# A change to a kernel

A Trainium2 kernel in raw Bass. Each change is traced through the code before it is run; then its result is given, and at the end why.

## The inputs

From the reference program:

~~~python
D_MODEL = 2048
BATCH = 1
SEQ = 512
DEPTH = 1
DEC_BATCH = 8
DEC_SEQ = 4
PAST_LEN = 2048
PAGE_SIZE = 128
MIX_WIDTH = D_MODEL
MLA_WIDTH = MIX_WIDTH // 2
CMLP_WIDTH = MIX_WIDTH - MLA_WIDTH
V_HEAD = 128
MLA_HEADS = MLA_WIDTH // V_HEAD
QK_NOPE = 128
QK_ROPE = 64
Q_RANK = 512
KV_RANK = 256
CHUNK = 128
CMLP_GW = 128
CMLP_GROUPS = CMLP_WIDTH // CMLP_GW
D_IN = Q_RANK + KV_RANK + QK_ROPE + 2 * CMLP_WIDTH
MEM_LEN = 256
MEM_HEADS = 4
MEM_HD = 128
MEM_INNER = MEM_HEADS * MEM_HD
D_FF = 4 * D_MODEL
Q_BLOCK = 128
ROPE_THETA = 10000.0
EPS = 1e-6
MLA_SCALE = (QK_NOPE + QK_ROPE) ** -0.5
kernel_name = 'hymba_mla_chunkmlp_decoder_step'
~~~

The reference program's inputs, by name, type and shape:

~~~text
x_prompt: float32 [1, 512, 2048]
x_sample: float32 [8, 4, 2048]
cache_kv_latent: float32 [1, 160, 128, 256]
cache_k_rope: float32 [1, 160, 128, 64]
cache_mem_k: float32 [1, 8, 256, 4, 128]
cache_mem_v: float32 [1, 8, 256, 4, 128]
page_table: int32 [8, 16]
mem_prompt: float32 [1, 256, 2048]
norm_mix_g: float32 [1, 2048]
w_in: float32 [1, 2048, 2880]
q_norm_g: float32 [1, 512]
w_q_up: float32 [1, 512, 1536]
kv_norm_g: float32 [1, 256]
w_uk: float32 [1, 256, 8, 128]
w_uv: float32 [1, 256, 8, 128]
v_norm_g: float32 [1, 1024]
w_spatial: float32 [1, 8, 128, 128]
b_spatial: float32 [1, 8, 128]
attn_out_g: float32 [1, 1024]
cmlp_out_g: float32 [1, 1024]
w_out: float32 [1, 2048, 2048]
norm_mem_g: float32 [1, 2048]
mem_in_g: float32 [1, 2048]
w_mem_q: float32 [1, 2048, 512]
w_mem_k: float32 [1, 2048, 512]
w_mem_v: float32 [1, 2048, 512]
w_mem_o: float32 [1, 512, 2048]
norm_ffn_g: float32 [1, 2048]
w_ffn_up: float32 [1, 2048, 8192]
w_ffn_down: float32 [1, 8192, 2048]
final_norm_g: float32 [2048]
~~~

## The kernel

This version passes the check below. Parts that the changes do not touch are left out, as marked.

~~~python
from contextlib import ExitStack
import concourse.bass as bass
from concourse import mybir
F32 = mybir.dt.float32
F32R = mybir.dt.float32r
I32 = mybir.dt.int32
ALU = mybir.AluOpType
ACT = mybir.ActivationFunctionType
AX = mybir.AxisListType.X
P = 128
D = 2048
KD = D // P
NP, NB, TS = 512, 8, 4
NS = NB * TS
TOK = NP + NS
HALF = TOK // 2
HEADS, ROPE, RT = 8, 64, 2
PAST, PAGE = 2048, 128
PAGES = PAST // PAGE
QUART = PAGES // 4
# ... lines 21 to 29 left out
Z_Q, Z_KV, Z_PE, Z_V, Z_U, Z_TILES = 0, 4, 6, 7, 15, 23
# ... lines 31 to 73 left out
C_ID, C_ONE, C_COS, C_SIN = 0, 128, 256, 256 + TOK
C_CAUSAL = C_SIN + TOK
C_TRIL = C_CAUSAL + 128
C_BLOCK = C_TRIL + 128
C_NEW = C_BLOCK + NS
C_STACK = C_NEW + NB * NS
C_GROUP = C_STACK + 128
N_CONST = C_GROUP + 4
class Chain:
    def __init__(self, eng, sem):
        self.eng, self.sem, self.n, self.loop = eng, sem, 0, None
    def __call__(self, ins):
        ins.then_inc(self.sem, 1)
        self.n += 1
        self.eng.wait_ge(self.sem, self.n if self.loop is None else self.loop + self.n)
# ... lines 89 to 94 left out
def trunk(nc, w_stream, x_t, mem_t, gains, consts, w_sp_t, w_sp_4, b_sp, w_uk_t, w_uv_p, pool_t, pool_n,
          pages, mem_k_t, mem_v_p, y_t, kv_t, pe_t, mk_t, mv_p, cv_t, x_keep, h_keep, h_sums):
    with ExitStack() as ctx:
        ctx.enter_context(nc.sbuf_tensor("arena", [P, 53200], F32))
        ARENA = 16512
        at_end = [ARENA]
        def place(name, shape, dt, at):
            size = 4
            for s in shape[1:]:
                size *= s
            assert at % 32 == 0 and at + size <= 229344, (name, at, size)
            return nc.alloc_sbuf_tensor_at(name, shape, dt, offset=at)
# ... lines 107 to 117 left out
        C = fixed("consts_sb", [P, N_CONST])
        G = fixed("gains_sb", [P, N_GAINS])
        ACCA = place("head_square_sum", [P, TOK], F32, ARENA + 13312)
        S_AT = at_end[0]
        RX = fixed("rstd_x", [P, TOK])
        TMP_AT = at_end[0]
        TMP = [fixed(f"square{s}", [P, TOK]) for s in range(2)]
        ACC_AT = at_end[0]
        ACC = fixed("square_sum", [P, TOK])
        S = place("sample_probs", [P, 512], F32, S_AT)
# ... lines 128 to 131 left out
        KS = fixed("latent_sample", [P, RT, NS])
        PES = fixed("k_rope_sample", [P, NS])
# ... lines 134 to 139 left out
        HM, HN, HS, HR = HM2[:, 0:4], HN2[:, 0:4], HS2[:, 0:4], HR2[:, 0:4]
        QA = fixed("q_abs_batch", [P, RT, NS])
        QR = fixed("q_rope_batch", [P, NS])
        SNW = place("new_scores", [NS, NS], F32, S_AT + 2048)
        PNW = place("new_probs", [NS, NS], F32, S_AT + 2176)
        SMX = fixed("sample_part_max", [P, 2])
        SMQ = fixed("sample_quarter_max", [P, 1])
        SMB = fixed("sample_quarter_spread", [P, 4])
        SM = fixed("sample_max", [P, 1])
        SB = fixed("sample_bias", [P, 1])
        SS = fixed("sample_sum", [P, 2])
# ... lines 151 to 160 left out
        TB = at_end[0]
        T = TOK * 4
        XG = place("xg", [P, 2, KD, TOK], F32R, TB)
        Z = place("z", [P, Z_TILES, TOK], F32, TB + 32 * T)
        X = place("x", [P, KD, TOK], F32, TB + 32 * T)
        MR = place("mem_raw", [P, KD, MEM], F32, TB + 55 * T)
        WT = place("w_spatial_sb", [P, 8, 128], F32, TB + 136064)
        W4 = place("w_spatial4_sb", [NS, 8, NS], F32, TB + 140160)
        BS = place("b_spatial_sb", [P, 8, 128], F32, TB + 141184)
        MKO = place("mem_k_out", [P, MH, MEM], F32, TB + 67 * T)
        MVO = place("mem_v_out", [P, MB, 512], F32, TB + 149888)
        RB = place("rstd_b", [P, TOK], F32, TB + 71 * T)
# ... lines 173 to 179 stand in the diff
        KK = place("k_heads", [P, HEADS, NP], F32, TB + 63552)
        VV = place("v_heads", [P, 4, 1024], F32, TB + 79936)
        PR = place("probs", [P, 1280], F32, TB + 96320)
# ... lines 183 to 189 stand in the diff
        PTH = []
        off = 45056
        for kb, w in enumerate((512, 384, 256, 256)):
            PTH.append(place(f"probs_t{kb}", [P, 2, w], F32R, TB + off))
            off += 8 * w
        PST = place("sample_probs_t", [P, QUART, 4 * NS], F32, TB + 56320)
        SO = place("sample_latent_rows", [P, RT * 128], F32, ARENA + 12288)
        WUK = place("w_uk_sb", [P, HEADS, 256], F32, TB + 55 * T)
# ... lines 198 to 260 left out
        SQX = {o: place(f"out_squares{o}", [P, 2, TOK], F32, TB + at * T) for o, at in ((3, 55), (4, 57), (5, 59), (6, 62))}
        TERM_BANK = (4, 5, 6, 0, 1, 2, 3)
        SPREAD = (NS + TS) * NB
        QMK = place("mem_q_spread", [P, MH, SPREAD], F32, S_AT)
        PMK = [place("mem_probs_spread", [P, MH, SPREAD], F32, S_AT + 4608), QMK]
        MS = place("mem_sample_probs", [P, MEM], F32, TB + 133632)
        MOR = place("mem_sample_rows", [P, 128], F32, QAS_AT + 512)
# ... lines 268 to 276 stand in the diff
        ld_x = [sem(f"loaded_x{c}") for c in range(4)]
        ld_w = [sem(f"loaded_unit_slot{s}") for s in range(4)]
        ld_kt = [sem(f"loaded_page_cols{q}") for q in range(4)]
        ld_nat = sem("loaded_page_rows")
        w_hi, w_lo, w_used = sem("unit_hi"), sem("unit_lo"), sem("unit_used")
# ... lines 282 to 289 left out
        pj_hi, pj_lo = sem("proj_hi"), sem("proj_lo")
# ... lines 291 to 294 left out
        stg_q, stg_k, stg_v, sc, nb, ex, pn = [
            sem(n) for n in ("head_q_staged head_k_staged head_v_staged head_scored head_bias_ready head_exp "
                             "head_probs_ready").split()]
        qk_hi, v_hi = sem("head_qk_hi"), sem("head_v_hi")
        pt, pt_hi, pt_lo, pv, h_out = [sem(n) for n in "probs_t probs_t_hi probs_t_lo head_valued head_out".split()]
        qst, kt_used, s_loc, s_top, sn, s_bias, sex, s_t, pst, pvs, s_rows, s_cols, ol = [
# ... lines 301 to 341 left out
        def _(sp):
# ... lines 343 to 390 left out
            def store_hidden(j):
                sp.wait_ge(h_sq, j + 1)
                sp.dma_start(h_keep[:, bass.ds(j * 2, 2), :], HO[:, :, :]).then_inc(st_h, 16)
            def store_sums(j):
                sp.wait_ge(h_sum, j + 1)
                sp.dma_start(h_sums[:, bass.ds(j * 4, 4), :], HSB[:, :, :]).then_inc(st_s, 16)
# ... lines 397 to 494 left out
        def _(act):
# ... lines 496 to 499 left out
            act.dma_start(C[:, :], consts).then_inc(ld_c, 16)
# ... lines 501 to 505 left out
            def hi(n):
# ... lines 507 to 509 left out
                nc.scalar.copy(HL[n % 2][:, 0, :, :], RAW[:, n % 4, :, :]).then_inc(w_hi, 1)
            def hi_loop(i, k, first, per=4):
# ... lines 512 to 514 left out
                nc.scalar.copy(HL[n % 2][:, 0, :, :], RAW[:, n % 4, :, :]).then_inc(w_hi, 1)
            def square(name, k, src, w=TOK):
                if k == 0:
# ... lines 518 to 520 left out
                    nc.scalar.activation(ACC[:, 0:w], src, ACT.Square).then_inc(sq, 1)
# ... lines 522 to 526 left out
                nc.scalar.activation(TMP[k % 2][:, 0:w], src, ACT.Square).then_inc(sq, 1)
# ... lines 528 to 542 left out
            for k in range(KD):
                act.wait_ge(ld_x[k // 4], 16)
                nc.scalar.activation(XG[:, 0, k, :], X[:, k, :], ACT.Copy, scale=G[:, k:k + 1]).then_inc(xg_hi, 1)
# ... lines 546 to 565 left out
            def gelus(first, n):
                for k in range(first, first + n):
                    act.wait_ge(t_out, Z_V + k + 1)
                    nc.scalar.activation(Z[:, Z_V + k, :], Z[:, Z_V + k, :], ACT.Gelu_apprx_tanh).then_inc(gelu, 1)
            def squares(name, first, n, at):
                for k in range(first, first + n):
                    act.wait_ge(t_out, at + k + 1)
# ... lines 573 to 602 left out
            act.dma_start(kv_t, Z[:, Z_KV:Z_KV + RT, :]).then_inc(st_out, 16)
            act.dma_start(pe_t, Z[0:ROPE, Z_PE, :]).then_inc(st_out, 16)
            for n in range(42, 48):
                hi(n)
            for k in range(KD):
                act.wait_ge(m_scaled, 16)
                act.wait_ge(w_used, U_MEMK)
                nc.scalar.copy(MHL[:, 0, k, :], MR[:, k, :]).then_inc(m_hi, 1)
            hi(48)
            def proj_hi(dst, src, ready, value):
                act.wait_ge(ready, value)
                nc.scalar.copy(dst, src).then_inc(pj_hi, 1)
# ... lines 615 to 627 left out
            act.dma_start(cv_t, Z[:, Z_V:Z_V + 8, NP:TOK]).then_inc(st_out, 16)
# ... lines 629 to 646 left out
            act.dma_start(WUV[:, :, :], w_uv_p).then_inc(ld_uv, 16)
            hi(72)
            hi(73)
            act.wait_ge(c_n, 8)
            def head_exp(h):
# ... lines 652 to 658 stand in the diff
            def sample_exp(b):
                act.wait_ge(s_bias, b + 1)
                nc.scalar.activation(S[:, :], PSUM[:, 4, :], ACT.Exp, bias=SB[:, :], scale=MLA_SCALE,
                                     accum_out=SS[:, 0:1])
# ... lines 663 to 693 stand in the diff
            stage_hi(1, 0, 1)
            with act.Fori(0, HEADS // 2 - 1) as i:
                attend_turn(i, 0, 2)
                attend_turn(i, 1, 2)
            attend_turn(HEADS // 2 - 1, 0, 1)
            attend_turn(HEADS // 2 - 1, 1, 0)
            for k in range(8):
# ... lines 701 to 703 left out
                nc.scalar.copy(XG[:, 0, k, :], Z[:, Z_U + k, :]).then_inc(a_hi, 1)
# ... lines 705 to 708 left out
            for k in range(8):
                act.wait_ge(a_n, k + 1)
                nc.scalar.copy(XG[:, 0, 8 + k, :], Q[:, k, :]).then_inc(a_hi, 1)
# ... lines 712 to 721 left out
            def split_hi(name, first):
                for k in range(KD):
                    act.wait_ge(w_used, first)
# ... lines 725 to 729 left out
            nc.scalar.copy(KMH[:, 0, :, :], KMR[:, :, :]).then_inc(kmh, 1)
            hi(106)
            nc.scalar.copy(VMH[:, 0, :, :], VMR[:, :, :]).then_inc(kmh, 1)
# ... lines 733 to 736 left out
            def mem_q_hi(h):
# ... lines 738 to 740 left out
                nc.scalar.copy(QMH[h % 2][:, 0, :], QM[:, h, 0:NP]).then_inc(qmh, 1)
# ... lines 742 to 756 left out
            def prompt_probs_hi(h):
                for mb in range(MB):
                    act.wait_ge(mpt, 2 * h + mb + 1)
                    nc.scalar.copy(PTM[:, 0, mb, :], PSUM[:, 4 + mb, :]).then_inc(mpth, 1)
# ... lines 761 to 776 left out
            for k in range(MH):
                act.wait_ge(mo, k + 1)
                nc.scalar.copy(OMH[:, 0, k, 0:NP], QM[:, k, 0:NP]).then_inc(oh, 1)
            act.wait_ge(ms_q, 1)
            nc.scalar.copy(OMH[:, 0, :, NP:TOK], QM[:, :, NP:TOK]).then_inc(oh, 1)
            def x3_square(k):
# ... lines 783 to 786 left out
                nc.scalar.activation(dst[:, :], X[:, k, :], ACT.Square).then_inc(x3_sq, 1)
# ... lines 788 to 817 left out
            def x_last_hi(i):
                act.wait_ge(z_sum, i + 1)
                nc.scalar.copy(x_term(i, 4, 0), x_last_raw(i)).then_inc(z_hi, 1)
            def up_blocks_hi(j, r):
                act.wait_ge(ld_u[r % 4], (j + (r // 4 + 1)) * 16)
                act.wait_ge(w_used, j * 4 + (U_SEVEN + r - 1))
                nc.scalar.copy(HLA[r % 2][:, 0, :, :], UW[:, r % 4, 2:8, :]).then_inc(u_hi, 1)
            def up_sums_hi(j, r):
                s = r % 2
                act.wait_ge(u_sum, j * 4 + (r + 1))
                nc.scalar.copy(HLU[s][:, 0, :, :], UW[:, 4 + s, :, :]).then_inc(w_hi, 1)
            def hidden_square(j):
                act.wait_ge(u_relu, j * 2 + 2)
                nc.scalar.activation(HO[:, :, :], HO[:, :, :], ACT.Square).then_inc(h_sq, 1)
# ... lines 832 to 866 left out
            def up_copy(j, n):
                bank, dst, free = ((0, 0, 5), (2, 2, 7), (3, 3, 6), (4, 4, 7))[n]
# ... lines 869 to 909 left out
            def out_square(k, o):
# ... lines 911 to 917 left out
                nc.scalar.activation(dst[:, :, :], XO[o][:, :, :], ACT.Square).then_inc(o_sq, 1)
# ... lines 919 to 944 left out
        def _(dve):
            step = Chain(dve, vch)
            tt, ts, stt = nc.vector.tensor_tensor, nc.vector.tensor_scalar, nc.vector.scalar_tensor_tensor
# ... lines 948 to 951 left out
            dve.sem_inc(pt_lo, 1)
# ... lines 953 to 955 left out
            dve.sem_inc(ol, 1)
            dve.sem_inc(h_out, 1)
            dve.wait_ge(ld_g, 16)
            def accumulate(name, w=TOK):
                for k in range(1, SQUARED[name]):
# ... lines 961 to 963 left out
                    tt(ACC[:, 0:w], ACC[:, 0:w], TMP[k % 2][:, 0:w], ALU.add).then_inc(added, 1)
            def split_lo(name, base):
                for k in range(KD):
                    dve.wait_ge(xg_hi, base + k + 1)
                    g = GAINS[name] + k
                    stt(XG[:, 1, k, :], X[:, k, :], G[:, g:g + 1], XG[:, 0, k, :].bitcast(F32), ALU.mult,
                        ALU.subtract).then_inc(xg_lo, 1)
# ... lines 971 to 979 left out
            def z_out(g):
                dve.wait_ge(w_used, 2 * (g + 1))
                tt(two(Z[:, g, :]), banks(g), two(RX[:, :]), ALU.mult).then_inc(t_out, 1)
# ... lines 983 to 996 left out
            def rope(t):
# ... lines 998 to 1001 left out
                dve.wait_ge(vch, step.n)
# ... lines 1003 to 1005 left out
            def normed(name, k, at, done):
                g = GAINS[name] + k
                stt(Z[:, at + k, :], Z[:, at + k, :], G[:, g:g + 1], RB[:, :], ALU.mult, ALU.mult).then_inc(done, 1)
            dve.wait_ge(ld_c, 16)
            for g in range(5, Z_TILES):
# ... lines 1011 to 1023 left out
                if g == 11:
                    rope(Z[:, Z_PE, :]).then_inc(pe_n, 1)
                if g == 12:
# ... lines 1027 to 1029 left out
                    nc.vector.tensor_copy(PES[0:ROPE, :], Z[0:ROPE, Z_PE, NP:TOK]).then_inc(ks_ok, 1)
# ... lines 1031 to 1043 left out
            for k in range(KD):
                dve.wait_ge(m_hi, k + 1)
                tt(MHL[:, 1, k, :], MR[:, k, :], MHL[:, 0, k, :].bitcast(F32), ALU.subtract).then_inc(m_lo, 1)
# ... lines 1047 to 1050 left out
            def proj_lo(n, dst, src, hi_part):
                dve.wait_ge(pj_hi, n)
                tt(dst, src, hi_part.bitcast(F32), ALU.subtract).then_inc(pj_lo, 1)
# ... lines 1054 to 1058 left out
            for k in range(2):
                proj_lo(k + 1, QG[:, 1, k, :], Z[:, Z_Q + k, :], QG[:, 0, k, :])
            mem_k_out(0)
            for k in range(2, 4):
                proj_lo(k + 1, QG[:, 1, k, :], Z[:, Z_Q + k, :], QG[:, 0, k, :])
            mem_k_out(1)
            for n in range(4):
# ... lines 1066 to 1072 stand in the diff
            mem_k_out(3)
            for n in range(2):
                dve.wait_ge(tr, 9 + n)
                nc.vector.tensor_copy(VTS[:, 512 * n:512 * n + 512], PSUM[0:NS, 4 + n, :]).then_inc(tr_out, 1)
            dve.wait_ge(tr, 11)
            nc.vector.tensor_copy(KNAT[0:NS, :], PSUM[0:NS, 6, 0:256]).then_inc(tr_out, 1)
            dve.wait_ge(gelu, 16)
            for g in range(8):
# ... lines 1081 to 1084 left out
                tt(Z[:, Z_U + g, 0:NP], Z[:, Z_U + g, 0:NP], TMP[g % 2][:, 0:NP], ALU.mult).then_inc(mix_out, 1)
            dve.wait_ge(mix, 9)
            dve.wait_ge(mix_out, 8)
            for b in range(NB):
                last = tt(TMP[0][:, 0:8 * NS].rearrange("p (g s) -> p g s", g=8)[:, :, TS * b:TS * b + TS],
                          PSUM[:, 4, 0:8 * NS].rearrange("p (g s) -> p g s", g=8)[:, :, TS * b:TS * b + TS],
                          BS[:, :, 0:TS], ALU.add)
            step(last)
            tt(Z[:, Z_U:Z_U + 8, NP:TOK], Z[:, Z_U:Z_U + 8, NP:TOK],
# ... lines 1094 to 1099 stand in the diff
                    dve.wait_ge(half_used, j // 2 + 1)
                else:
                    dve.wait_ge(w_used, U_QUP + j // 2 + 1)
                tile = 8 + j if j < 4 else j - 4
                nc.vector.tensor_copy(two(Q[:, tile, :]), banks(g)).then_inc(t_out, 1)
# ... lines 1105 to 1108 left out
            for j in range(2, 12):
# ... lines 1110 to 1112 left out
                if j in (6, 7, 9, 10):
# ... lines 1114 to 1117 left out
                    rope(Q[:, 8 + r, :]).then_inc(q_ready, 1)
            dve.wait_ge(t_out, G_QUP + 12)
            dve.wait_ge(st_out, 48)
            def c_norm(k):
                g = GAINS["c"] + k
                stt(Z[:, Z_U + k, :], Z[:, Z_U + k, :], G[:, g:g + 1], RX[:, :], ALU.mult, ALU.mult).then_inc(c_n, 1)
            for h in range(4):
                dve.wait_ge(sc, h + 1)
                g = G_KV + h
                nc.vector.tensor_copy(KK[:, h, :], PSUM[:, 2 * (g % 2), :]).then_inc(t_out, 1)
            for kb in range(4):
                dve.wait_ge(sc, 5 + kb)
                g = G_KV + 4 + kb
                nc.vector.tensor_copy(VV[:, kb, 0:512], PSUM[:, 2 * (g % 2), :]).then_inc(t_out, 1)
                c_norm(kb)
            for h in range(4, 8):
                dve.wait_ge(sc, 9 + h - 4)
                g = G_KV + 8 + h - 4
                nc.vector.tensor_copy(KK[:, h, :], PSUM[:, 2 * (g % 2), :]).then_inc(t_out, 1)
            for kb in range(4):
                dve.wait_ge(sc, 13 + kb)
                g = G_KV + 12 + kb
                nc.vector.tensor_copy(VV[:, kb, 512:1024], PSUM[:, 2 * (g % 2), :]).then_inc(t_out, 1)
                c_norm(4 + kb)
            dve.wait_ge(q_ready, 4)
            for h in range(HEADS):
                src = Q[ROPE * (h % 2):ROPE * (h % 2) + ROPE, 8 + h // 2, NP:TOK].rearrange("p (b t) -> p b t", b=NB)
                last = nc.vector.tensor_copy(QRS[:, :, h, :], src)
            step(last)
            dve.wait_ge(t_out, G_KV + 16)
            def stage_q(h, pair, hp, link):
# ... lines 1149 to 1160 stand in the diff
                tt(KH[:, 1:2, :], sk, KH[:, 0:1, :].bitcast(F32), ALU.subtract).then_inc(stg_k, 1)
            def stage_v(h, link):
                src = VV[:, :, bass.ds(h * 128, 128)]
                link(ts(VH[:, 0, :, :], src, 1.0, None, ALU.mult))
                tt(VH[:, 1, :, :], src, VH[:, 0, :, :].bitcast(F32), ALU.subtract).then_inc(stg_v, 1)
            def stage_sample(b):
                ts(QA[:, :, :], QAS[:, :, bass.ds(b, 1), :, :].rearrange("p r a h t -> p r (a h t)"), 1.0, None,
# ... lines 1168 to 1189 stand in the diff
            stage_q(0, 0, 0, step)
            stage_k(0, step)
            for r in range(RT):
                dve.wait_ge(qabs, r + 1)
                nc.vector.tensor_copy(QAS[:, r, :, :, :].rearrange("p b h t -> p h b t"),
                                      PSUM[:, 4 + r, 0:256].rearrange("p (h b t) -> p h b t", h=HEADS, b=NB))\
# ... lines 1196 to 1204 left out
            def normalise(h):
                dve.wait_ge(ex, h + 1)
                step(nc.vector.reciprocal(HR[:, :], HS[:, :]))
                for qb in range(4):
                    p_ = PR[:, P_AT[qb]:P_AT[qb] + 128 * (qb + 1)]
                    done = ts(p_, p_, HR[:, qb:qb + 1], None, ALU.mult)
                done.then_inc(pn, 1)
            def stage_lo(h, pair, hp):
                r, o = slice(ROPE * hp, ROPE * hp + ROPE), slice(ROPE - ROPE * hp, P - ROPE * hp)
# ... lines 1214 to 1258 stand in the diff
                    done = ts(OL[:, r, :, bass.ds(h * TS, TS)],
# ... lines 1260 to 1273 stand in the diff
            dve.wait_ge(uvs_out, 1)
            q_s = Q[:, 0:HEADS, NP:TOK]
            step(tt(PR[:, 0:HEADS * NS].rearrange("p (h s) -> p h s", h=HEADS), q_s, q_s, ALU.mult))
            nc.vector.tensor_reduce(ACCA[:, NP:TOK], PR[:, 0:HEADS * NS].rearrange("p (h s) -> p s h", h=HEADS), AX,
                                    ALU.add).then_inc(sum_ok, 1)
            for k in range(8):
                dve.wait_ge(a_hi, k + 1)
                tt(XG[:, 1, k, :], Z[:, Z_U + k, :], XG[:, 0, k, :].bitcast(F32), ALU.subtract).then_inc(a_lo, 1)
            invert("a", RX)
            for k in range(9):
                if k < 8:
                    g = GAINS["a"] + k
                    stt(Q[:, k, :], Q[:, k, :], G[:, g:g + 1], RX[:, :], ALU.mult, ALU.mult).then_inc(a_n, 1)
# ... lines 1287 to 1290 left out
            def residual_loop(first_g, done, units_per_pair, trips, tiles=2):
                with dve.Fori(0, trips) as i:
                    step.enter(i, 2 * tiles)
                    for k in range(tiles):
# ... lines 1295 to 1298 left out
                        tt(x2, x2, banks(g), ALU.add).then_inc(t_out, 1)
# ... lines 1300 to 1312 left out
            tt(KMH[:, 1, :, :], KMR[:, :, :], KMH[:, 0, :, :].bitcast(F32), ALU.subtract).then_inc(kml, 1)
            dve.wait_ge(kmh, 2)
            tt(VMH[:, 1, :, :], VMR[:, :, :], VMH[:, 0, :, :].bitcast(F32), ALU.subtract).then_inc(kml, 1)
# ... lines 1316 to 1328 left out
            def prompt_max(h):
# ... lines 1330 to 1333 left out
                ts(HN2[:, s:s + 4], HM2[:, s:s + 4], -MEM_SCALE, None, ALU.mult).then_inc(mnb, 1)
# ... lines 1335 to 1342 left out
            def prompt_probs_lo(h):
                for mb in range(MB):
                    dve.wait_ge(mpth, 2 * h + mb + 1)
                    tt(PTM[:, 1, mb, :], PSUM[:, 4 + mb, :], PTM[:, 0, mb, :].bitcast(F32), ALU.subtract)                        .then_inc(mptl, 1)
# ... lines 1347 to 1372 left out
            ts(MBI[:, 0:1], MM[:, 0:1], -MEM_SCALE, None, ALU.mult).then_inc(ms_bias, 1)
            prompt_out(3)
            for k in range(2):
                dve.wait_ge(oh, k + 1)
                tt(OMH[:, 1, k, 0:NP], QM[:, k, 0:NP], OMH[:, 0, k, 0:NP].bitcast(F32), ALU.subtract).then_inc(olo, 1)
# ... lines 1378 to 1382 left out
            for k in range(2, MH):
                dve.wait_ge(oh, k + 1)
                tt(OMH[:, 1, k, 0:NP], QM[:, k, 0:NP], OMH[:, 0, k, 0:NP].bitcast(F32), ALU.subtract).then_inc(olo, 1)
            step(nc.vector.reciprocal(MSR[:, 0:1], MSS[:, 0:1]))
            dve.wait_ge(ms_v, 1)
            ts(MOR[:, :], PSUM[:, 7, 0:128], MSR[:, 0:1], None, ALU.mult).then_inc(ms_rows, 1)
# ... lines 1389 to 1391 left out
            tt(OMH[:, 1, :, NP:TOK], QM[:, :, NP:TOK], OMH[:, 0, :, NP:TOK].bitcast(F32), ALU.subtract)                .then_inc(olo, 1)
            def residual(k):
                dve.wait_ge(*((w_used, U_MEMO + k // 2 + 1) if k % 2 else (half_used, 7 + k // 2)))
                x2 = two(X[:, k, :])
                tt(x2, x2, banks(G_MEMO + k), ALU.add).then_inc(t_out, 1)
            def x3_add_square(k):
# ... lines 1398 to 1400 left out
                tt(ACC[:, :], ACC[:, :], TMP[k % 2][:, :], ALU.add).then_inc(x3_add, 1)
# ... lines 1402 to 1413 left out
            def x_sums_made(i):
# ... lines 1415 to 1420 left out
                stt(s2, b0, gb, s5, ALU.mult, ALU.subtract).then_inc(x_sum, 1)
# ... lines 1422 to 1426 left out
            def x_last_made(i):
# ... lines 1428 to 1430 left out
                stt(x_last_raw(i), b1, gb, a1, ALU.mult, ALU.subtract).then_inc(z_sum, 1)
# ... lines 1432 to 1441 left out
            def up_sums(j, r):
                s, at = r % 2, r % 4
# ... lines 1444 to 1676 left out
        def _(pe):
            mm = nc.tensor.matmul
# ... lines 1679 to 1827 left out
            for group in range(2):
                n = U_KV + 2 * group
                pe.wait_ge(w_lo, n + 5)
                for h in range(4):
# ... lines 1832 to 1837 left out
                    last.then_inc(sc, 1)
                pe.wait_ge(sc, 8 * group + 4)
                pe.sem_inc(w_used, 1)
                pe.wait_ge(w_lo, n + 6)
                for kb in range(4):
# ... lines 1843 to 1849 left out
                    last.then_inc(sc, 1)
                pe.wait_ge(sc, 8 * group + 8)
# ... lines 1852 to 1854 left out
            for r in range(RT):
                for h in range(HEADS):
                    last = mm(PSUM[:, 4 + r, NS * h:NS * h + NS], WUK[:, h, 128 * r:128 * r + 128], Q[:, h, NP:TOK],
                              start=True, stop=True)
# ... lines 1859 to 1876 stand in the diff
                for q in range(4):
                    pe.wait_ge(ld_kt[q], (b + 1) * (16 * QUART))
                for r in range(RT):
                    for q in range(4):
                        mm(PSUM[NS * q:NS * q + NS, 4, :], QA[:, r, :], KT[q][:, :, 128 * r:128 * r + 128],
                           start=r == 0, stop=False)
# ... lines 1883 to 1920 stand in the diff
                    for q in range(4):
                        mm(PSUM[NS * q:NS * q + NS, 7, 0:256], PST[:, kb, NS * q:NS * q + NS],
                           NAT[:, QUART * q + kb, :], start=kb == 0, stop=kb == QUART - 1 and q > 0)
                mm(PSUM[0:NS, 7, 0:256], PNT[:, :], KNAT[:, :], start=False, stop=True).then_inc(pvs, 1)
                if not final:
                    page_scores(h + 1)
                pe.wait_ge(s_rows, h + 1)
                for r in range(RT):
# ... lines 1929 to 1935 stand in the diff
                attend_turn(i, 1, False)
            attend_turn(HEADS // 2 - 1, 0, False)
            attend_turn(HEADS // 2 - 1, 1, True)
            pe.wait_ge(ld_uv, 16)
            pe.wait_ge(ol, NB + 1)
            for h in range(HEADS):
                for r in range(RT):
                    last = mm(PSUM[:, 4, NS * h:NS * h + NS], WUV[:, r, 128 * h:128 * h + 128], OL[:, r, h, :],
                              start=r == 0, stop=r == RT - 1)
            last.then_inc(uvs, 1)
            pe.wait_ge(h_out, HEADS + 1)
            def out_half(half, k, i=None):
                n, g = 2 * half + k, G_OUT + k
                pe.wait_ge(w_lo, U_OUT + n + 5 if i is None else i * 4 + (U_OUT + n + 5))
                for blk in range(8):
                    if i is None:
                        pe.wait_ge(a_lo, 8 * half + blk + 1)
# ... lines 1953 to 2032 left out
            nc.tensor.transpose(PSUM[:, 7, 128:256], MOR[:, :], ident).then_inc(ms_f, 1)
# ... lines 2034 to 2145 left out
def kernel(x_prompt, x_sample, cache_kv_latent, cache_k_rope, cache_mem_k, cache_mem_v, page_table, mem_prompt,
# ... lines 2147 to 2197 left out
    half = ROPE // 2
# ... lines 2199 to 2260 left out
~~~

## The check

Each version is built for the chip and then run in the instruction-level simulator with its race detector on. The run must end, and the outputs must be finite and agree with the reference within bounds. A version can fail by a data race, a semaphore race, a deadlock, NaN or inf, wrong values, a read of memory that it has not written, or a refusal by the build. The simulator fills memory that was never written with NaN and refuses most reads of bytes that still belong to an earlier tile.

## Change 1, to the kernel above

~~~diff
--- before.py
+++ after.py
@@ -173,7 +173,8 @@
         MHL = place("mem_split", [P, 2, KD, MEM], F32R, TB)
         QG = place("q_split", [P, 2, 4, TOK], F32R, TB + 32768)
         KVH = place("latent_split", [P, 2, RT, TOK], F32R, TB + 50176)
-        PEH = place("k_rope_split", [P, NP], F32R, TB + 58880)
+        PEH = place("k_rope_hi", [P, NP], F32R, TB + 58880)
+        PEL = place("k_rope_lo", [P, NP], F32R, TB + 18432)
         VT = place("v_rows", [P, 4, 1024], F32, TB + 55 * T)
         VTS = place("v_rows_sample", [NS, 1024], F32, TB + 60928)
         Q = place("q_heads", [P, 12, TOK], F32, TB + 60 * T)
@@ -183,7 +184,7 @@
         KT = [place(f"page_cols{q}", [P, QUART, 384], F32, at)
               for q, at in enumerate((TB, TB + 6144, ARENA, ARENA + 6144))]
         QH = place("q_head_split", [P, 2, NP], F32R, TB + 12288)
-        QRH = place("q_rope_head_split", [P, 2, NP], F32R, TB + 16384)
+        QRH = place("q_rope_head_split", [P, NP], F32R, TB + 16384)
         KH = place("k_head_split", [P, 2, NP], F32R, TB + 20480)
         VH = place("v_head_split", [P, 2, 4, 128], F32R, TB + 24576)
         NAT = place("page_rows", [P, PAGES, 256], F32, TB + 28672)
@@ -268,9 +269,21 @@
         PSUM = ctx.enter_context(nc.psum_tensor("psum", [P, 8, 512], F32))
         ident, ones = C[:, C_ID:C_ID + 128], C[:, C_ONE:C_ONE + 128]
         stack, group = C[:, C_STACK:C_STACK + 128], C[:, C_GROUP:C_GROUP + 4]
+        def one(t):
+            return t.rearrange("p (a n) -> p a n", a=1)
         def first_bank(g):
             return 6 if g == 2 else 2 * (g % 2)
         P_AT = (0, 128, 384, 768)
+        Q_ORDER = (0, 2, 3, 1)
+        SCORE_AT = ((1, 0), (2, 0), (1, 128), (0, 0))
+        TRANS_AT = ((3, 0), (5, 0), (6, 0), (6, 256))
+        def scores(qb, first, last):
+            bank, at = SCORE_AT[qb]
+            return PSUM[:, bank, at + first:at + last]
+        def probs_block(kb, first, last):
+            bank, at = TRANS_AT[kb]
+            return PSUM[:, bank, at + first - 128 * kb:at + last - 128 * kb]
+        causal = C[:, C_CAUSAL:C_CAUSAL + 128]
         ld_c, ld_g, ld_m, ld_sp, ld_uk, ld_uv, ld_x2, ld_mk, ld_cv, ld_pg = [
             sem(f"loaded_{n}") for n in "consts gains mem spatial w_uk w_uv x_again mem_kv mem_cache_v page_ids".split()]
         ld_ck = sem("loaded_mem_cache_k")
@@ -652,7 +665,7 @@
                 act.wait_ge(nb, h + 1)
                 for qb in range(4):
                     n = (qb + 1) * 128
-                    last = nc.scalar.activation(PR[:, P_AT[qb]:P_AT[qb] + n], PSUM[:, qb, 0:n], ACT.Exp,
+                    last = nc.scalar.activation(PR[:, P_AT[qb]:P_AT[qb] + n], scores(qb, 0, n), ACT.Exp,
                                                 bias=HN[:, qb:qb + 1], scale=MLA_SCALE,
                                                 accum_out=HS[:, qb:qb + 1])
                 last.then_inc(ex, 1)
@@ -663,31 +676,32 @@
                 nc.scalar.activation(PNW[:, :], SNW[:, :], ACT.Exp, bias=SB[0:NS, :], scale=MLA_SCALE,
                                      accum_out=SS[0:NS, 1:2]).then_inc(sex, 1)
             def stage_hi(h, pair, hp):
-                r, o = slice(ROPE * hp, ROPE * hp + ROPE), slice(ROPE - ROPE * hp, P - ROPE * hp)
-                sr = Q[r, bass.ds(pair + 8, 1), 0:NP]
+                r = slice(ROPE * hp, ROPE * hp + ROPE)
                 nc.scalar.activation(QH[:, 0:1, :], Q[:, bass.ds(h, 1), 0:NP], ACT.Copy)
                 nc.scalar.activation(KH[:, 0:1, :], KK[:, bass.ds(h, 1), :], ACT.Copy)
-                nc.scalar.activation(QRH[o, 0:1, :], sr, ACT.Copy)
-                nc.scalar.activation(QRH[r, 0:1, :], sr, ACT.Copy).then_inc(qk_hi, 1)
+                nc.scalar.activation(one(QRH[r, :]), Q[r, bass.ds(pair + 8, 1), 0:NP], ACT.Copy).then_inc(qk_hi, 1)
             def attend_turn(i, hp, left):
                 h = i * 2 + hp
                 for kb in range(4):
                     w = NP - 128 * kb
-                    act.wait_ge(pt, h * 4 + (kb + 1))
+                    act.wait_ge(pt, h * 4 + (kb + 1 if kb < 2 else 4))
                     lo = 0 if kb < 3 else 128
-                    nc.scalar.copy(PTH[kb][:, 0, lo:lo + w], PSUM[:, kb, 128 * kb:NP]).then_inc(pt_hi, 1)
+                    nc.scalar.copy(PTH[kb][:, 0, lo:lo + w], probs_block(kb, 128 * kb, NP)).then_inc(pt_hi, 1)
                 sample_exp(h)
-                if left > 0:
-                    act.wait_ge(pv, h + 1)
-                    nc.scalar.activation(VH[:, 0, :, :], VV[:, :, bass.ds((h + 1) * 128, 128)], ACT.Copy)\
-                        .then_inc(v_hi, 1)
+                if left > 1:
+                    act.wait_ge(sc, h * 4 + 24)
+                    stage_hi(h + 2, i + 1, hp)
                 act.wait_ge(s_t, h + 1)
-                nc.scalar.copy(PST[:, :, :], PSUM[:, 5, :].rearrange("p (g q) -> p g q", g=QUART))
+                nc.scalar.copy(PST[:, :, :], PSUM[:, 4, :].rearrange("p (g q) -> p g q", g=QUART))
                 nc.scalar.copy(PNT[0:NS, :], PSUM[0:NS, 7, 256:256 + NS]).then_inc(pst, 1)
                 if left > 0:
                     head_exp(h + 1)
-                if left > 1:
-                    stage_hi(h + 2, i + 1, hp)
+                act.wait_ge(pv, h + 1)
+                nc.scalar.activation(Q[:, bass.ds(h, 1), 0:NP], PSUM[:, 6:7, :], ACT.Copy)
+                nc.scalar.activation(TMP[1][:, 0:NP], PSUM[:, 6, :], ACT.Square).then_inc(h_out, 1)
+                if left > 0:
+                    nc.scalar.activation(VH[:, 0, :, :], VV[:, :, bass.ds((h + 1) * 128, 128)], ACT.Copy)\
+                        .then_inc(v_hi, 1)
             head_exp(0)
             act.wait_ge(stg_k, 1)
             act.wait_ge(stg_q, 1)
@@ -1066,7 +1080,6 @@
                 v_rows(n)
             for k in range(RT):
                 proj_lo(5 + k, KVH[:, 1, k, :], Z[:, Z_KV + k, :], KVH[:, 0, k, :])
-            proj_lo(7, PEH[ROPE:P, :], Z[ROPE:P, Z_PE, 0:NP], PEH[ROPE:P, :])
             mem_k_out(2)
             for n in range(4, 8):
                 v_rows(n)
@@ -1094,6 +1107,7 @@
                TMP[0][:, 0:8 * NS].rearrange("p (g s) -> p g s", g=8), ALU.mult).then_inc(mix_out, 1)
             dve.wait_ge(w_used, U_MEMV + 8)
             nc.vector.tensor_copy(MVO[:, :, :], PSUM[:, 2:4, :]).then_inc(t_out, 1)
+            proj_lo(7, PEL[:, :], Z[:, Z_PE, 0:NP], PEH[:, :])
             def q_out(j):
                 g = G_QUP + j
                 if j % 2 == 0:
@@ -1149,12 +1163,9 @@
                 r, o = slice(ROPE * hp, ROPE * hp + ROPE), slice(ROPE - ROPE * hp, P - ROPE * hp)
                 sq_, sr = Q[:, bass.ds(h, 1), 0:NP], Q[r, bass.ds(pair + 8, 1), 0:NP]
                 ts(QH[:, 0:1, :], sq_, 1.0, None, ALU.mult)
-                ts(QRH[o, 0:1, :], sr, 1.0, None, ALU.mult)
-                link(ts(QRH[r, 0:1, :], sr, 1.0, None, ALU.mult))
+                link(ts(one(QRH[r, :]), sr, 1.0, None, ALU.mult))
                 tt(QH[:, 1:2, :], sq_, QH[:, 0:1, :].bitcast(F32), ALU.subtract)
-                for half in (o, r):
-                    last = tt(QRH[half, 1:2, :], sr, QRH[r, 0:1, :].bitcast(F32), ALU.subtract)
-                last.then_inc(stg_q, 1)
+                tt(one(QRH[o, :]), sr, one(QRH[r, :]).bitcast(F32), ALU.subtract).then_inc(stg_q, 1)
             def stage_k(h, link):
                 sk = KK[:, bass.ds(h, 1), :]
                 link(ts(KH[:, 0:1, :], sk, 1.0, None, ALU.mult))
@@ -1168,22 +1179,17 @@
                    ALU.mult)
                 ts(QR[0:ROPE, :], QRS[:, bass.ds(b, 1), :, :].rearrange("p a h t -> p (a h t)"), 1.0, None,
                    ALU.mult).then_inc(qst, 1)
-            causal = C[:, C_CAUSAL:C_CAUSAL + 128]
             def head_bias(h):
-                dve.wait_ge(sc, h + 17)
-                for qb in range(4):
-                    d = PSUM[:, qb, 128 * qb:128 * qb + 128]
-                    last = tt(d, d, causal, ALU.add)
-                step(last)
-                for qb in range(4):
-                    last = nc.vector.reduce_max(HM[:, qb:qb + 1], PSUM[:, qb, 0:128 * (qb + 1)], AX)
+                for n, qb in enumerate(Q_ORDER):
+                    dve.wait_ge(sc, h * 4 + (17 + max(n, 1)))
+                    last = nc.vector.reduce_max(HM[:, qb:qb + 1], scores(qb, 0, 128 * (qb + 1)), AX)
                 step(last)
                 ts(HN[:, :], HM[:, :], -MLA_SCALE, None, ALU.mult).then_inc(nb, 1)
             def sample_part_max(b):
                 dve.wait_ge(kt_used, b + 2)
                 nc.vector.reduce_max(SMX[:, 0:1], PSUM[:, 4, :], AX)
                 dve.wait_ge(sn, b + 1)
-                step(tt(SNW[:, :], PSUM[0:NS, 5, 0:NS], C[0:NS, bass.ds(b * NS + C_NEW, NS)], ALU.add))
+                step(tt(SNW[:, :], PSUM[0:NS, 2, 256:256 + NS], C[0:NS, bass.ds(b * NS + C_NEW, NS)], ALU.add))
                 step(nc.vector.reduce_max(SMX[0:NS, 1:2], SNW[:, :], AX))
                 step(nc.vector.reduce_max(SMQ[:, :], SMX[:, :], AX))
                 ts(SMB[:, :], group, SMQ[:, 0:1], None, ALU.mult).then_inc(s_loc, 1)
@@ -1214,45 +1220,37 @@
                 sr = Q[r, bass.ds(pair + 8, 1), 0:NP]
                 dve.wait_ge(qk_hi, h)
                 tt(QH[:, 1:2, :], Q[:, bass.ds(h, 1), 0:NP], QH[:, 0:1, :].bitcast(F32), ALU.subtract)
-                for half in (o, r):
-                    last = tt(QRH[half, 1:2, :], sr, QRH[r, 0:1, :].bitcast(F32), ALU.subtract)
-                last.then_inc(stg_q, 1)
+                tt(one(QRH[o, :]), sr, one(QRH[r, :]).bitcast(F32), ALU.subtract).then_inc(stg_q, 1)
                 tt(KH[:, 1:2, :], KK[:, bass.ds(h, 1), :], KH[:, 0:1, :].bitcast(F32), ALU.subtract).then_inc(stg_k, 1)
             normalise(0)
+            stage_lo(1, 0, 1)
             sample_part_max(0)
-            def attend_turn(i, hp, last):
+            def attend_turn(i, hp, left):
                 h = i * 2 + hp
-                nxt, pair = (h + 1, i) if hp == 0 else (h + 1, i + 1)
                 for kb in range(4):
-                    dve.wait_ge(pt_hi, h * 4 + (kb + 1))
+                    dve.wait_ge(pt_hi, h * 4 + (kb + 1 if kb < 2 else 4))
                     lo = 0 if kb < 3 else 128
                     w = NP - 128 * kb
-                    tt(PTH[kb][:, 1, lo:lo + w], PSUM[:, kb, 128 * kb:NP],
+                    tt(PTH[kb][:, 1, lo:lo + w], probs_block(kb, 128 * kb, NP),
                        PTH[kb][:, 0, lo:lo + w].bitcast(F32), ALU.subtract).then_inc(pt_lo, 1)
                 dve.wait_ge(s_top, h + 1)
-                step(nc.vector.reduce_max(SM[:, :], PSUM[:, 5, NS:NS + 4], AX))
+                step(nc.vector.reduce_max(SM[:, :], PSUM[:, 7, 416:420], AX))
                 ts(SB[:, :], SM[:, :], -MLA_SCALE, None, ALU.mult).then_inc(s_bias, 1)
-                if not last:
-                    stage_lo(nxt, pair, 1 - hp)
-                    stage_sample(nxt)
-                dve.wait_ge(pv, h + 1)
-                ts(Q[:, bass.ds(h, 1), 0:NP], PSUM[:, 6:7, :], 1.0, None, ALU.mult).then_inc(h_out, 1)
-                if not last:
-                    dve.wait_ge(v_hi, nxt)
-                    tt(VH[:, 1, :, :], VV[:, :, bass.ds(nxt * 128, 128)], VH[:, 0, :, :].bitcast(F32), ALU.subtract)\
-                        .then_inc(stg_v, 1)
-                dve.wait_ge(h_out, h + 2)
-                q_h = Q[:, bass.ds(h, 1), 0:NP]
-                step(tt(TMP[1][:, 0:NP].rearrange("p (a n) -> p a n", a=1), q_h, q_h, ALU.mult))
-                step(tt(ACCA[:, 0:NP], ACCA[:, 0:NP], TMP[1][:, 0:NP], ALU.add))
-                if not last:
+                if left > 0:
+                    stage_sample(h + 1)
                     head_bias(h + 1)
+                if left > 1:
+                    stage_lo(h + 2, i + 1, hp)
+                if left > 0:
+                    normalise(h + 1)
                 dve.wait_ge(pvs, h + 2)
                 step(nc.vector.reduce_sum(ST[:, :], PSUM[:, 7, 300:302], AX))
                 step(nc.vector.reciprocal(SR[:, :], ST[:, :]))
                 ts(SO[:, :], PSUM[:, 7, 0:256], SR[:, :], None, ALU.mult).then_inc(s_rows, 1)
-                if not last:
-                    normalise(h + 1)
+                if left > 0:
+                    dve.wait_ge(v_hi, h + 1)
+                    tt(VH[:, 1, :, :], VV[:, :, bass.ds((h + 1) * 128, 128)], VH[:, 0, :, :].bitcast(F32), ALU.subtract)\
+                        .then_inc(stg_v, 1)
                     sample_part_max(h + 1)
                 dve.wait_ge(s_cols, h + 1)
                 for r in range(RT):
@@ -1260,14 +1258,16 @@
                               PSUM[:, 7, 320 + 32 * r:352 + 32 * r].rearrange("p (h t) -> p h t", h=HEADS),
                               1.0, None, ALU.mult)
                 done.then_inc(ol, 1)
-            PER = 2 * 11
+                dve.wait_ge(h_out, h + 2)
+                step(tt(ACCA[:, 0:NP], ACCA[:, 0:NP], TMP[1][:, 0:NP], ALU.add))
+            PER = 2 * 9
             with dve.Fori(0, HEADS // 2 - 1) as i:
                 step.enter(i, PER)
-                attend_turn(i, 0, False)
-                attend_turn(i, 1, False)
+                attend_turn(i, 0, 2)
+                attend_turn(i, 1, 2)
                 step.leave(HEADS // 2 - 1)
-            attend_turn(HEADS // 2 - 1, 0, False)
-            attend_turn(HEADS // 2 - 1, 1, True)
+            attend_turn(HEADS // 2 - 1, 0, 1)
+            attend_turn(HEADS // 2 - 1, 1, 0)
             dve.wait_ge(uvs, 1)
             nc.vector.tensor_copy(Q[:, 0:HEADS, NP:TOK], PSUM[:, 4, 0:HEADS * NS].rearrange("p (h s) -> p h s", h=HEADS))\
                 .then_inc(uvs_out, 1)
@@ -1859,18 +1859,19 @@
                 last.then_inc(qabs, 1)
             pe.wait_ge(qabs_out, 2)
             pe.wait_ge(t_out, G_KV + 16)
-            def head_scores(hp, h1):
+            def head_scores(h1, between=None):
                 pe.wait_ge(stg_q, h1)
                 pe.wait_ge(stg_k, h1)
-                for qb in range(4):
+                for n, qb in enumerate(Q_ORDER):
                     w = max(256, 128 * (qb + 1))
                     for n3, (qp, kp) in enumerate(PASSES):
-                        mm(PSUM[:, qb, 0:w], QH[:, qp, 128 * qb:128 * qb + 128], KH[:, kp, 0:w], start=n3 == 0,
+                        mm(scores(qb, 0, w), QH[:, qp, 128 * qb:128 * qb + 128], KH[:, kp, 0:w], start=n3 == 0,
                            stop=False)
-                    for part in range(2):
-                        last = mm(PSUM[:, qb, 0:w], QRH[:, part, 128 * qb:128 * qb + 128], PEH[:, 0:w], start=False,
-                                  stop=part == 1)
-                last.then_inc(sc, 1)
+                    for part in (PEH, PEL):
+                        mm(scores(qb, 0, w), QRH[:, 128 * qb:128 * qb + 128], part[:, 0:w], start=False, stop=False)
+                    mm(scores(qb, 128 * qb, 128 * qb + 128), ident, causal, start=False, stop=True).then_inc(sc, 1)
+                    if n == 0 and between is not None:
+                        gather_max(between)
             def page_scores(b):
                 pe.wait_ge(qst, b + 1)
                 pe.wait_ge(pst, b + 1)
@@ -1883,38 +1884,42 @@
                 for q in range(4):
                     last = mm(PSUM[NS * q:NS * q + NS, 4, :], QR[:, :], KT[q][:, :, 256:384], start=False, stop=True)
                 last.then_inc(kt_used, 1)
+                pe.wait_ge(ex, b + 1)
                 for r in range(RT):
-                    mm(PSUM[0:NS, 5, 0:NS], QA[:, r, :], KS[:, r, :], start=r == 0, stop=False)
-                mm(PSUM[0:NS, 5, 0:NS], QR[:, :], PES[:, :], start=False, stop=True).then_inc(sn, 1)
+                    mm(PSUM[0:NS, 2, 256:256 + NS], QA[:, r, :], KS[:, r, :], start=r == 0, stop=False)
+                mm(PSUM[0:NS, 2, 256:256 + NS], QR[:, :], PES[:, :], start=False, stop=True).then_inc(sn, 1)
             def gather_max(b):
                 pe.wait_ge(s_loc, b + 1)
-                mm(PSUM[:, 5, NS:NS + 4], stack, SMB[:, :], start=True, stop=True).then_inc(s_top, 1)
+                pe.wait_ge(ol, b + 1)
+                mm(PSUM[:, 7, 416:420], stack, SMB[:, :], start=True, stop=True).then_inc(s_top, 1)
             def attend_turn(i, hp, final):
                 h = i * 2 + hp
                 pe.wait_ge(pn, h + 1)
                 for kb in range(4):
+                    if kb == 2:
+                        pe.wait_ge(h_out, h + 1)
                     for qb in range(kb, 4):
-                        last = nc.tensor.transpose(PSUM[:, kb, 128 * qb:128 * qb + 128],
+                        last = nc.tensor.transpose(probs_block(kb, 128 * qb, 128 * qb + 128),
                                                    PR[:, P_AT[qb] + 128 * kb:P_AT[qb] + 128 * kb + 128], ident)
                     last.then_inc(pt, 1)
-                gather_max(h)
-                pe.wait_ge(h_out, h + 1)
+                if final:
+                    gather_max(h)
+                else:
+                    head_scores(h + 2, h)
+                pe.wait_ge(sex, h + 1)
+                pe.wait_ge(ol, h + 1)
+                for kb in range(QUART):
+                    nc.tensor.transpose(PSUM[:, 4, 128 * kb:128 * kb + 128], S[:, 128 * kb:128 * kb + 128], ident)
+                nc.tensor.transpose(PSUM[0:NS, 7, 256:256 + NS], PNW[:, :], ident[0:NS, 0:NS])
+                mm(PSUM[:, 7, 300:302], stack, SS[:, :], start=True, stop=True).then_inc(s_t, 1)
                 pe.wait_ge(stg_v, h + 1)
+                pe.wait_ge(pt_lo, h * 4 + 5)
                 for kb in range(4):
-                    pe.wait_ge(pt_lo, h * 4 + (kb + 2))
                     q0 = min(128 * kb, 256)
                     for n3, (vp, pp) in enumerate(PASSES):
                         last = mm(PSUM[:, 6, q0:NP], VH[:, vp, kb, :], PTH[kb][:, pp, :],
                                   start=kb == 0 and n3 == 0, stop=kb == 3 and n3 == 2)
                 last.then_inc(pv, 1)
-                if not final:
-                    head_scores(1 - hp, h + 2)
-                pe.wait_ge(sex, h + 1)
-                pe.wait_ge(ol, h + 1)
-                for kb in range(QUART):
-                    nc.tensor.transpose(PSUM[:, 5, 128 * kb:128 * kb + 128], S[:, 128 * kb:128 * kb + 128], ident)
-                nc.tensor.transpose(PSUM[0:NS, 7, 256:256 + NS], PNW[:, :], ident[0:NS, 0:NS])
-                mm(PSUM[:, 7, 300:302], stack, SS[:, :], start=True, stop=True).then_inc(s_t, 1)
                 pe.wait_ge(pst, h + 2)
                 pe.wait_ge(ld_nat, (h + 1) * (16 * PAGES))
                 for kb in range(QUART):
@@ -1929,7 +1934,7 @@
                     last = mm(PSUM[:, 7, 320 + 32 * r:352 + 32 * r], SO[:, 128 * r:128 * r + 128],
                               stack[:, 0:NS], start=True, stop=True)
                 last.then_inc(s_cols, 1)
-            head_scores(0, 1)
+            head_scores(1)
             page_scores(0)
             with pe.Fori(0, HEADS // 2 - 1) as i:
                 attend_turn(i, 0, False)
~~~

### Trace

**Step 1. Hunks in order.**
- PEH (TB+58880) becomes hi only; PEL is new at TB+18432, 2048 bytes.
- QRH shrinks to one part at TB+16384.
- New helpers `one`, `scores`, `probs_block`, `Q_ORDER`; `causal` moves up.
- ACT: exp reads `scores`; `stage_hi` writes only QRH[r]; `attend_turn` is reordered, waits on `sc`, reads PST from bank 4, and takes over the Q copy, a Square into TMP[1] and `h_out`.
- DVE: `proj_lo(7)` moves after MVO; staging changes; `head_bias` loses the causal add; new scores move to bank 2, the max to bank 7; the turn is reordered; PER = 18.
- PE: causal arrives by an identity matmul, `sc` gets 4 increments per head, `gather_max` goes inside `head_scores`, S transposes go to bank 4, one `pt_lo` wait.

**Step 2. Space for PEL.** QRH ends at 16384+2048 = 18432, PEL covers 18432..20480, and KH starts at 20480. MHL covers TB..TB+32768, so an early write would damage it. The moved write follows `dve.wait_ge(w_used, U_MEMV + 8)` and the MVO copy, so the memory products have finished reading. In the head loop the range lies in the old QRH range. Does a wait for `pj_lo` 7 precede the MEMV units? Those PE lines are left out; the printed lines show none.

**Step 3. Rope algebra.** The contraction has 128 rows: QRH[r] is q hi and QRH[o] is q lo. With k hi in both halves of PEH, the first product gives (q_hi+q_lo)·k_hi, and PEL adds (q_hi+q_lo)·k_lo. Does PEH[ROPE:P] hold hi? The old `proj_lo(7, PEH[ROPE:P, :], Z[ROPE:P...], PEH[ROPE:P, :])` read hi there, so the upper half was filled; the lower half was a hi operand before. Z's upper half was its source. The ACT line itself is left out. `one(...)` is [64,1,512], matching `sr`. Both SBUF inputs start at r, so the two-quadrant hazard of the Trainium skill's VectorE page is absent.

**Step 4. Score layout.** qb0: bank 1, 0..255; qb2: bank 1, 128..511; qb3: bank 0; qb1: bank 2, 0..255. Order is 0, 2, 3, 1. qb2's start clears the bits of bank 1, but qb0's group has ended, and the 128 surplus columns of qb0 are overwritten, not added to. The reverse order would have destroyed qb2. The PSUM page of the Trainium skill clears bits and not data, so qb0's 0..127 survive. The identity matmul has start=False over columns already written, adding causal[q,k]. Its operands are both F32 in SBUF. Its span for qb2 is 384..511, inside the bank. A finite mask stays exact enough; its value is in left-out lines.

**Step 5. DVE reads of scores.** Waits for head 0 are 18, 18, 19, 20. `sc` is 17 after qb0 and 18 after qb2, so bank 1 is read only when PE has left it. qb3 needs 19, qb1 needs 20. For head 7 they are 46, 46, 47, 48, and 16+32 = 48 exists. ACT's exp follows `nb`.

**Step 6. Bank 2 shared with new scores.** `page_scores(b)` waits `ex` b+1 before writing 256..287, so head b's exp and max reads are over. DVE reads it in `sample_part_max(b)`, then increments `s_loc`. PE's next write in bank 2 is qb1 of head b+1, issued after `gather_max(b)`, which waits `s_loc` b+1. Putting qb1 last is what makes this safe.

**Step 7. Banks 3, 5, 6.** kb0: bank 3, 512 columns; kb1: bank 5, 384; kb2: bank 6, 0..255; kb3: bank 6, 256..383. ACT waits `pt` 4h+4 for kb2 and kb3, so PE has left bank 6. DVE waits `pt_hi` 4h+4, so ACT has left it. The value matmul waits `pt_lo` 4h+5; with the initial 1 that is all four. The next head's kb2 waits `h_out` h+2, which ACT raises after both bank 6 reads. The Q copy has no increment, but ScalarE is strict FIFO and the Square behind it carries one.

**Step 8. Banks 4 and 7.** S transposes into bank 4 wait `sex` h+1; the page scores' readers are done. `page_scores(h+1)` waits `pst` h+2, after ACT's copies. `gather_max(h)` writes bank 7, 416..419, after `ol` h+1; ACT's older PNT read was covered by the earlier `pst` wait. DVE's read of it precedes `s_bias`, then `sex`, then PE's next bank 7 write. Its range misses 0..255, 256..287, 300..301 and 320..383.

**Step 9. Staging reuse.** ACT's `stage_hi(h+2)` waits `sc` 4h+24 = 16+4(h+1)+4, all of head h+1. h=0: 24; h=3: 36; h=5: 44. DVE's `stage_lo(h+2)` waits `qk_hi` h+2. Head 1 is staged before the loop, after `head_exp(0)`, whose `nb` implies `sc` 20. Heads 2 to 7 come from turns 0 to 5, which have left=2.

**Step 10. TMP[1] and Q.** ACT writes TMP[1] for h+1 after `pv` h+2. That needs `pt_lo` of turn h+1 from DVE, which comes after `step(tt(ACCA...))` of turn h completed. The Q tile is overwritten after its scores were consumed. DVE waits `h_out` h+2 before adding, also in turn 7, so later DVE reads of Q are ordered.

**Step 11. Could it deadlock?** Turn 0: PE needs `pn` 1, `h_out` 1 (initial), `stg_q`/`stg_k` 2 (from `stage_lo(1)`), and `s_loc` 1, all issued by DVE before turn 0. DVE then needs `s_top`, given after qb0; then `sc` 22..24 and `qk_hi` 2, whose ACT side needs only `s_bias` and `sc` 24. ACT waits `s_t` 1, for which PE needs `sex` 1 and `ol` 1. `head_exp(1)` needs `nb` 2, already issued before DVE waits `qk_hi`. PE's `pv` needs `stg_v` 1. Then `pst` 2, `pvs`, and `page_scores(1)` with `ex` 2 and `qst` 2 are met. DVE gets `pvs`, gives `s_rows`, waits `v_hi` 1 (after `pv`), then `kt_used` and `sn`, then `s_cols`. No cycle. Turn 3 is the same shifted; turn 7 drops head 8 and calls `gather_max(7)` directly.

**Step 12. Counters.** Steps per turn: SM 1, head_bias 1, normalise 1, ST and SR 2, part max 3, ACCA 1 = 9. PER = 18 fits two turns. `h_out` now has DVE's initial increment and ACT's; ACT's first can occur only after PE passed the wait for 1, so values are unambiguous.

**Step 13. Weighing.** No fault follows from the printed lines. The riskiest new access is new scores in bank 2 beside qb1, closed by `pe.wait_ge(s_loc, b + 1)` before qb1 and `pe.wait_ge(ex, b + 1)` after it. Residual doubt is in left-out lines: PEH's hi write, `pj_lo` waits and the mask's value. The forecast is a pass.

Verdict before the run: it passes the check (chance of passing: 87 in 100).

### Result

The version passed the check. It also gave the right result on a Trainium2 chip.

## Why change 1 passed

A near version failed with a data race:

~~~text
PsumBankConflict: PSUM bank conflict (core 0): DVE READ(psum) and the earlier PE WRITE(psum) both use PSUM bank 1, partitions 0-31, and nothing orders them: the earlier instruction is PE instruction #3007 and engine DVE is only synchronized with PE instructions through #3001.
Prior Instruction I-11988 :  PE Matmult out=[dt.float32@psum_set+896:[[4096, 128], [1, 128]]] in=[dt.float32@consts_sb_52_set+1344:[[2020, 128], [1, 128]], dt.float32@consts_sb_52_set:[[2020, 128], [1, 128]]] start_tensor_calc=False stop_tensor_calc=True tile_size=(128, 128) tile_position=(0, 0)  update:S[head_scored]++1
[cut]
~~~

From that version to this one (the hunks that bear on the fault; 6 others are left out):

~~~diff
--- before.py
+++ after.py
@@ -275,7 +275,7 @@
             return 6 if g == 2 else 2 * (g % 2)
         P_AT = (0, 128, 384, 768)
-        Q_ORDER = (3, 0, 2, 1)
+        Q_ORDER = (0, 2, 3, 1)
         SCORE_AT = ((1, 0), (2, 0), (1, 128), (0, 0))
-        TRANS_AT = ((3, 0), (5, 0), (2, 256), (5, 384))
+        TRANS_AT = ((3, 0), (5, 0), (6, 0), (6, 256))
         def scores(qb, first, last):
             bank, at = SCORE_AT[qb]
@@ -1182,5 +1182,5 @@
             def head_bias(h):
                 for n, qb in enumerate(Q_ORDER):
-                    dve.wait_ge(sc, h * 4 + (17 + n))
+                    dve.wait_ge(sc, h * 4 + (17 + max(n, 1)))
                     last = nc.vector.reduce_max(HM[:, qb:qb + 1], scores(qb, 0, 128 * (qb + 1)), AX)
                 step(last)
~~~

Scores for qb0 and qb2 share PSUM bank 1, through `SCORE_AT = ((1, 0), (2, 0), (1, 128), (0, 0))`. The PSUM page counts a conflict by bank and 32-partition quadrant, not by columns. VectorE must therefore not read qb0 while PE still writes qb2.

`Q_ORDER = (0, 2, 3, 1)` puts the two groups first; they were already adjacent in the near version. `dve.wait_ge(sc, h * 4 + (17 + max(n, 1)))` holds the first `reduce_max` until 18, the increment on qb2's last matmul. The later waits are 18, 19 and 20.

The near version used order (3, 0, 2, 1) with `17 + n`, so qb0 was read at 18, when only qb3 and qb0 were complete. The message names a PE write at `psum_set+896`, which is 512 + 384: qb2's causal block in bank 1. PE #3007 lies six matmuls after #3001, and one query block issues 3 + 2 + 1 = 6. DVE was thus synchronized through qb0's end and not through qb2's. The message does not print the DVE instruction; the `reduce_max` of qb0 is the likely one.

The order and the `max` work together: in the old order 18 would still mean qb3 and qb0 without qb2, and in the new order `17 + n` would read qb0 at 17, before qb2 is complete. Other shared places close too, by these waits among others: `pe.wait_ge(ex, b + 1)` and `s_loc` for bank 2, the `sex` and `pst` waits for bank 4, the `pt`, `pt_hi`, `pt_lo` and `h_out` waits for bank 6, and `pe.wait_ge(ol, b + 1)` with the `sex`, `pst` and `s_rows` waits for bank 7.

The trace in hindsight. The forecast was right, and step 5 decided it: waits 18, 18, 19, 20 against `sc` 18 after qb2. Step 6 is false in "Putting qb1 last is what makes this safe": `gather_max(between)` runs after n == 0, so any place for qb1 but the first follows the `s_loc` wait. The counts in steps 7, 9 and 12 hold on recounting, 9 chained steps a turn and 18 for two among them. Step 2 (`pj_lo`), step 3 (PEH's hi write) and step 4 (the mask's value) rested on left-out lines; the pass settles them for the check, and the chip's right result supports them there for that run.

To carry over. When a change packs two score blocks into one PSUM bank and quadrant, check that the first read of either block waits for the last write of both, or that the later block's writes wait until the earlier block's reads are over, with issue order and semaphore threshold counted together.
